# A change to a kernel

A Trainium2 kernel in raw Bass. Each change is traced through the code before it is run; then its result is given, and at the end why.

## The inputs

From the reference program:

~~~python
D_MODEL = 2048
BATCH = 1
SEQ = 256
DEPTH = 1
Q_BLOCK = 128
HEAD_WIDTH = 128
MLA_HEADS = (D_MODEL // 2) // HEAD_WIDTH
MLA_NOPE_DIM = 128
MLA_ROPE_DIM = 64
MLA_V_DIM = 128
MLA_QK_DIM = MLA_NOPE_DIM + MLA_ROPE_DIM
MLA_Q_RANK = 768
MLA_KV_RANK = 512
MLA_WIDTH = MLA_HEADS * MLA_V_DIM
FOX_HEADS = (D_MODEL // 2) // HEAD_WIDTH
FOX_HEAD_DIM = HEAD_WIDTH
FOX_WIDTH = FOX_HEADS * FOX_HEAD_DIM
D_MIX = MLA_WIDTH + FOX_WIDTH
ROPE_THETA = 10000.0
NORM_EPS = 1e-6
IN_SPLITS = (MLA_Q_RANK, MLA_KV_RANK, MLA_ROPE_DIM, MLA_WIDTH,
             FOX_WIDTH, FOX_WIDTH, FOX_WIDTH, FOX_HEADS, FOX_WIDTH)
D_IN = (MLA_Q_RANK + MLA_KV_RANK + MLA_ROPE_DIM + MLA_WIDTH
        + 4 * FOX_WIDTH + FOX_HEADS)
HEAD_DIM = 128
HEADS_PER_GROUP = 4
DILATED_GROUPS = ((128, 1), (512, 4), (2048, 16))
N_ATT_GROUPS = 3
N_ATT_HEADS = N_ATT_GROUPS * HEADS_PER_GROUP
ATT_WIDTH = N_ATT_HEADS * HEAD_DIM
ATT_OUT_WIDTH = HEADS_PER_GROUP * HEAD_DIM
ROPE_DIM = HEAD_DIM // 4
def setup_inputs(seed=0):
    out = dict(first_inputs(seed))
    for name, value in second_inputs(seed + 1).items():
        if name != "x":
            out[name + "_2"] = value
    return out
def setup_inputs(seed=0):
    import zlib
    import numpy as np
    out = dict(_drawn_inputs(seed))
    spreads = {}
    factors = {'g_q_latent': 8.0,
     'g_kv_latent': 5.775,
     'g_post': 3.767,
     'ffn1_norm_2': 3.575,
     'mix_norm_2': 2.919,
     'sg_ln_g_2': 6.772,
     'sg_ln_b_2': 30.933,
     'sg_b_2': 4.781,
     'ffn2_norm_2': 4.054,
     'b_forget': 57.032}
    for name, (base, spread) in spreads.items():
        noise = np.random.default_rng([zlib.crc32(name.encode()), seed]).standard_normal(out[name].shape)
        drawn = base * np.exp(spread * noise) if base else spread * noise
        out[name] = __import__('jax').numpy.asarray(drawn.astype(out[name].dtype))
    for name, factor in factors.items():
        out[name] = (out[name] * factor).astype(out[name].dtype)
    return out
~~~

## The kernel

This version passes the check below. Parts that the changes do not touch are left out, as marked.

~~~python
import itertools
import math
from contextlib import ExitStack
import concourse.bass as bass
from concourse import mybir
F32 = mybir.dt.float32
F32R = mybir.dt.float32r
I32 = mybir.dt.int32
ACT = mybir.ActivationFunctionType
ALU = mybir.AluOpType
AX = mybir.AxisListType
P = 128
D = 2048
SEQ = 256
HALVES = SEQ // P
W = 512
KD = D // P
CHUNKS = D // W
FF = 5632
KF = FF // P
FF_CHUNKS = FF // W
QUAD = 32
QUADS = P // QUAD
TURN = HALVES * W // QUADS
# ... lines 25 to 43 left out
SG_W = SG_GROUPS * P
# ... lines 45 to 49 left out
RING = 4
AHEAD = 3
G_D = KD // TILES
# ... lines 53 to 60 left out
FOURS = 2
FOUR_PARTS = ("four_left", "four_right", "outer", "inner")
def four(k):
    return [(part, k) for part in FOUR_PARTS]
CHUNK_ORDER = ([("left", k) for k in range(2, 7)] + four(0) + [("left", 7), ("right", 2)] + four(1)
               + [("right", k) for k in range(3, G_D)])
CHUNK_GROUPS = len(CHUNK_ORDER)
LAST_FOUR = max(o for o, (kind, _) in enumerate(CHUNK_ORDER) if kind == "inner")
# ... lines 69 to 79 stand in the diff
FFN_TURN = 2
FFN_TURNS = (FF_CHUNKS - 1) // FFN_TURN
# ... lines 82 to 93 left out
DOWN_ORDERS = [down_order(5, 7, 3), down_order(6, 4, 3)]
DOWN_LAST_FOUR = [max(o for o, (kind, _) in enumerate(order) if kind == "inner") for order in DOWN_ORDERS]
# ... lines 96 to 116 left out
CHUNK_LOADS = sum(kind not in SUM_KINDS for kind, _ in CHUNK_ORDER)
FFN_LOADS = sum(kind not in SUM_KINDS for kind, _ in FFN_ORDER)
LOADS_BEFORE = list(itertools.accumulate((kind not in SUM_KINDS for kind in KINDS), initial=0))
def kind_of(m):
    return KINDS[m] if m < ALL_GROUPS else None
# ... lines 122 to 125 left out
    while kind_of(m) in SUM_KINDS or load_index(m) != n:
# ... lines 127 to 133 left out
EX_MIX = EX_X1 + CHUNKS - 1
# ... lines 135 to 160 left out
    for _ in range(4):
# ... lines 162 to 170 left out
def outer_tiles(m):
    left, right = load_index(m) % RING, load_index(m + 1) % RING
    blocks = (TILES * left, TILES * right + 1)
    if blocks[0] < blocks[1]:
        return slice(blocks[0], blocks[1] + 1, blocks[1] - blocks[0]), 0
# ... lines 176 to 182 stand in the diff
        if self.turn is not None and self.adds.get(what):
            v = v + self.turn * (times * self.adds[what] // ring)
        return v
    def loop(self, engine, turns, adds):
        with engine.Fori(0, turns) as i:
            before = dict(self.n)
# ... lines 189 to 194 left out
        self.turn, self.adds = None, {}
def build(nc, x, positions, w_in, w_uq, w_ukv, b_forget, w_out, g_post, ffn1_w_gate_2, ffn1_w_up_2,
# ... lines 197 to 199 left out
    with ctx:
        LINE = 2048
        top = (nc.sbuf_base + LINE - 1) // LINE * LINE
        def place_at(name, shape, dt, offset):
            size = int(np_prod(shape[1:])) * 4
            assert offset + size <= nc.sbuf_usable_end, (name, offset + size, nc.sbuf_usable_end)
            return nc.alloc_sbuf_tensor_at(name, shape, dt, offset=offset), (offset + size + 31) // 32 * 32
        xres, top = place_at("xres", [P, HALVES, D], F32, top)
        act_hi, top = place_at("act_hi", [P, KD, SEQ], F32R, top)
        act_lo, top = place_at("act_lo", [P, KD, SEQ], F32R, top)
        raw, top = place_at("raw", [P, RING, TILES, W], F32, top)
        whi, top = place_at("whi", [P, RING, TILES, W], F32R, top)
        wlo, top = place_at("wlo", [P, RING, TILES, W], F32R, top)
        fix, top = place_at("fix", [P, 544], F32, top)
        ident, mla_mask, tri, inv_freq = fix[:, 0:128], fix[:, 128:384], fix[:, 384:512], fix[:, 512:544]
        gain_rows, top = place_at("gain_rows", [GAIN_ROWS, P], F32, top)
        gains, top = place_at("gains", [P, GAIN_ROWS], F32, top)
        stats, top = place_at("stats", [P, HALVES, 4, 6], F32, top)
        stats2, top = place_at("stats2", [P, HALVES, 4, 6], F32, top)
        moments, top = place_at("moments", [P, len(NORMS), HALVES, 2], F32, top)
        ms, top = place_at("ms", [P, len(NORMS), HALVES], F32, top)
        root, top = place_at("root", [P, len(NORMS), HALVES], F32, top)
        rs, top = place_at("rs", [P, len(NORMS), HALVES], F32, top)
        soft, top = place_at("soft", [P, 4, HALVES], F32, top)
        share, top = place_at("share", [P, 4, HALVES], F32, top)
        spare, top = place_at("spare", [P, HALVES], F32, top)
        ssq, top = place_at("ssq", [P, 3, HALVES], F32, top)
        region = top = (top + LINE - 1) // LINE * LINE
        lat, top = place_at("lat", [P, HALVES, LAT], F32, region)
        kv, top = place_at("kv", [P, HALVES, HEADS * 2 * P], F32, top)
        gpost = kv[:, 0, :]
        gate_tmp = kv[:, 1, 0:HALVES * W].rearrange("p (h n) -> p h n", h=HALVES)
        fox, top = place_at("fox", [P, HALVES, 3 * FOX], F32, top)
        o_sb, top = place_at("o_sb", [P, HALVES, D], F32, top)
        s1 = lat[:, 0, 0:384]
        pos_i, top = place_at("pos_i", [P, HALVES], I32, top)
        pos_f, top = place_at("pos_f", [P, HALVES], F32, top)
        angle, top = place_at("angle", [P, 4, HALVES, ROPE // 2], F32, top)
        krT_even = angle[:].rearrange("p a h d -> p (a h d)")
        forget, top = place_at("forget", [P, 8, HALVES, HEADS], F32, top)
        ncT, top = place_at("ncT", [HEADS, SEQ], F32, top)
        ones, top = place_at("ones", [P, P], F32, top)
        bfb, top = place_at("bfb", [P, HEADS], F32, top)
        q_at = (top + LINE - 1) // LINE * LINE
        q, top = place_at("q", [P, HALVES, HEADS * QK], F32, q_at)
        lat_hi, top = place_at("lat_hi", [P, 10, SEQ], F32R, top)
        lat_lo, top = place_at("lat_lo", [P, 10, SEQ], F32R, top)
        krT_odd_at = top
        o_hi, top = place_at("o_hi", [P, KD, SEQ], F32R, q_at)
        o_lo, top = place_at("o_lo", [P, KD, SEQ], F32R, top)
        nc_rows = [place_at(f"nc_rows{i}", [P, HEADS // 2, SEQ], F32, q_at + (12 + 16 * i) * SEQ * 4)[0] for i in range(2)]
        krT_odd, top = place_at("krT_odd", [P, SEQ], F32, max(top, krT_odd_at))
# ... lines 252 to 254 left out
        CHUNK = HALVES * W
        late = [place_at(f"late{i}", [P, CHUNK], F32, q_at + (12 + 4 * i) * 1024)[0] for i in range(5)]
# ... lines 257 to 264 left out
        fox_turned = o_sb[:, 0, FOX:FOX + CHUNK]
        fox_back = [o_sb[:, 1, FOX:FOX + CHUNK]] * 2 + [late[2][:], fox[:, 0, FOX:FOX + CHUNK]]
# ... lines 267 to 274 stand in the diff
        four_hi, four_lo = (h[:, KF - 4 * FFN_FOURS // TILES:KF, :].rearrange("p k n -> p (k n)").rearrange(
            "p (q i n) -> p q i n", q=FFN_FOURS, i=4) for h in (h_hi, h_lo))
        early_tile = KF - 4 * FFN_FOURS // TILES - W // SEQ
        early_all, _ = place_at("early_all", [P, KF * SEQ // W + 1, W], F32, region + early_tile * SEQ * 4)
        early_sums = early_all[:, 0:KF * SEQ // W + 1:KF * SEQ // W, :]
        down_hi, down_lo = (a[:, KD - 2 * DOWN_FOURS:KD, :].rearrange("p k n -> p (k n)").rearrange(
            "p (q i n) -> p q i n", q=DOWN_FOURS, i=4) for a in (act_hi, act_lo))
        down_raw = h_sb[:].rearrange("p h n -> p (h n)").rearrange("p (q i n) -> p q i n", q=TILES, i=4)
# ... lines 283 to 289 stand in the diff
        merged_at = top
        merged_hi, top = place_at("merged_hi", [P, KD, SEQ], F32R, top)
        merged_lo, top = place_at("merged_lo", [P, KD, SEQ], F32R, top)
        qk2, top = place_at("qk2", [P, HALVES, 2 * ATT_W], F32, region)
        assert top == merged_at
        v2, top = place_at("v2", [P, HALVES, ATT_W], F32, top)
        u2, top = place_at("u2", [P, HALVES, SG_W], F32, top)
        vs2, top = place_at("vs2", [P, HALVES, SG_W], F32, top)
# ... lines 298 to 300 left out
        att_hi, top = place_at("att_hi", [P, PER_GROUP, SEQ], F32R, top)
        att_lo, top = place_at("att_lo", [P, PER_GROUP, SEQ], F32R, top)
        att_o, top = place_at("att_o", [P, HALVES, W], F32, top)
        s2_at = top
        s2, top = place_at("s2", [P, GROUPS_M, 384], F32, top)
        pt2_at = top
        pt2, top = place_at("pt2", [P, GROUPS_M, 384], F32, top)
        qkT2_at = top
        qkT2, top = place_at("qkT2", [P, 2 * SEQ], F32, top)
        wspT, top = place_at("wspT", [P, SG_GROUPS, P], F32, top)
        assert top == qkT2_at + 2 * CHUNK * 4
        merge_hi, _ = place_at("merge_hi", [P, FOURS, 4, P], F32R, qkT2_at)
        merge_lo, _ = place_at("merge_lo", [P, FOURS, 4, P], F32R, qkT2_at + CHUNK * 4)
        qkv_left, _ = place_at("qkv_left", [P, HALVES, W], F32, qkT2_at)
        qkv_right, _ = place_at("qkv_right", [P, HALVES, W], F32, qkT2_at + CHUNK * 4)
        qkv_hi, _ = place_at("qkv_hi", [P, FOURS, 4, P], F32R, s2_at - CHUNK * 4)
        qkv_lo, _ = place_at("qkv_lo", [P, FOURS, 4, P], F32R, pt2_at)
        mfix, top = place_at("mfix", [P, 832], F32, top)
        ln_gb, top = place_at("ln_gb", [P, 3 * HALVES * W], F32, top)
        ln_g, ln_b = ln_gb[:, 0:SG_W], ln_gb[:, SG_W:2 * SG_W]
# ... lines 321 to 327 left out
        mix_turned, _ = place_at("mix_turned", [P, CHUNK], F32, top_of_att + CHUNK * 4)
        turned_s, _ = place_at("turned_s", [P, CHUNK], F32, s2_at)
        back_s, _ = place_at("back_s", [P, CHUNK], F32, pt2_at)
# ... lines 331 to 336 left out
        first_rows, _ = place_at("first_rows", [P, CHUNK], F32, top_of_att)
        flat_vs = vs2[:].rearrange("p h n -> p (h n)")
        mix_back = ([flat_vs[:, i * CHUNK:(i + 1) * CHUNK] for i in range(3)]
# ... lines 340 to 343 left out
        acc = [ctx.enter_context(nc.psum_tensor(f"acc{i}", [P, HALVES, W], F32)) for i in range(2)]
        tr = [ctx.enter_context(nc.psum_tensor(f"tr{i}", [P, W], F32)) for i in range(2)]
        s_ps = ctx.enter_context(nc.psum_tensor("s_ps", [P, W], F32))
        o_ps = ctx.enter_context(nc.psum_tensor("o_ps", [P, W], F32))
        q1, q5, q6, q7 = s_ps, o_ps, tr[0], tr[1]
        def sem(name):
            return ctx.enter_context(nc.semaphore(name))
# ... lines 351 to 359 left out
        acc_free = [sem(f"acc_free{i}") for i in range(2)]
        chunk_ready = sem("chunk_ready")
        chunk_split = sem("chunk_split")
# ... lines 363 to 380 left out
        wsp_in, mfix_in, ln_in, gpost_in, gfinal_in = (sem("wsp_in"), sem("mfix_in"), sem("ln_in"),
# ... lines 382 to 385 left out
        vector_step = sem("vector_step")
        pool_step = sem("pool_step")
# ... lines 388 to 404 stand in the diff
        def _(sp):
            at = Place()
            def load(w, k, col, width=W, extra=None):
                n = load_index(at.n["group"])
# ... lines 409 to 416 stand in the diff
                cols = slice(col, col + main) if isinstance(col, int) else bass.ds(col, main)
                sp.dma_start(raw[:, slot, tiles, 0:main], rows[:, :, cols]).then_inc(raw_in[slot], 16)
# ... lines 419 to 474 left out
            def paired(w, left, right):
# ... lines 476 to 510 left out
        def _(pool):
            nc.gpsimd.memset(ones[:], 1.0).then_inc(ones_ready, 1)
            pool.wait_ge(group_used, G_D)
            pool.dma_start(bfb[:], b_forget[:, :].partition_broadcast(P)).then_inc(bias_in, 16)
            blocks = [d.rearrange("(a j) q r -> q j a r", a=QUADS) for d in turn_dram]
            def exchange(n, left, back, run=TURN):
                pool.wait_ge(turned, n + 1)
                pool.dma_start(turn_dram[n % 2][:, :, 0:run],
                               left.rearrange("p (q r) -> p q r", q=QUADS)).then_inc(turn_left, 16)
                pool.wait_ge(turn_left, 16 * (n + 1))
                if n:
                    pool.wait_ge(turn_landed, 16 * QUADS * n)
                if n == EX_FOX[1]:
                    pool.wait_ge(rows_copied, 4)
                if n == EX_PAIR[0]:
                    pool.wait_ge(rows_copied, 3)
                elif n in EX_PAIR:
                    pool.wait_ge(pair_copied, EX_PAIR.index(n))
                elif n in EX_LATE:
                    pool.wait_ge(pair_copied, PAIRS + EX_LATE.index(n))
# ... lines 531 to 556 stand in the diff
                exchange(EX_FOX[i], fox_turned, fox_back[i])
                exchange(EX_PAIR[i], pair_turned, pair_back, PAIR // QUADS)
            pool.wait_ge(forget_v, 5)
            pool.dma_start(nc_dram, ncT[:]).then_inc(nc_left, 16)
            pool.wait_ge(nc_left, 16)
            for part in range(2):
                pool.dma_start(nc_rows[part][:], nc_dram[part * (HEADS // 2):(part + 1) * (HEADS // 2), :]
                               .partition_broadcast(P)).then_inc(nc_landed, 16)
            for i in range(CHUNKS - 1):
                exchange(EX_LATE[i], late_turned, late_back, PAIR // QUADS)
                exchange(EX_O[i], o_turned, o_back)
            pool.wait_ge(values_done, 2 * HEADS)
            pool.dma_start(gpost[:], g_post[:, :].partition_broadcast(P)).then_inc(gpost_in, 16)
            ffn(FFN_AT[0], EX_FFN1, ffn1_w_gate_2, ffn1_w_up_2, 0)
# ... lines 571 to 586 stand in the diff
            for c in range(SG_W // W):
                cols = slice(c * W, (c + 1) * W)
                pool.wait_ge(ln_centred, c + 1)
                for half in range(HALVES):
# ... lines 591 to 594 left out
                    nc.gpsimd.tensor_tensor(vs2[:, half, cols], vs2[:, half, cols], ln_b[:, cols],
                                            ALU.add).then_inc(ln_done, 1)
# ... lines 597 to 607 left out
            pool.wait_ge(chunk_split, CHUNK_SPLITS)
            pool.dma_start(gfinal[:], final_norm_2[:, :].partition_broadcast(P)).then_inc(gfinal_in, 16)
        @block.tensor
        def _(pe):
            at = Place()
            at.n["post_hi"], chunks_split = POST_HI, [0]
            def groups(count, hi, lo, width=W, opening_from=None, between=None, ends_by_half=0):
                if at.n["unit"] >= 2:
                    pe.wait_ge(acc_free[at.n["unit"] % 2], at.target("unit", 0, 2, 2))
                if at.n["chunk"] and opening_from is None:
                    pe.wait_ge(chunk_split, at.target("chunk"))
                pair = acc[at.n["unit"] % 2]
# ... lines 620 to 652 left out
                for j in range(opens, count - ends_by_half):
# ... lines 654 to 659 left out
                    if opening_from == POST_OPENED and j % 2 == 0:
                        pe.wait_ge(chunk_split, chunks_split[0] + j // 2 + 1)
# ... lines 662 to 680 left out
            def paired(order, hi, lo, comb_hi, comb_lo, ends_by_half=0):
                left, right = acc[at.n["unit"] % 2], acc[(at.n["unit"] + 1) % 2]
                pe.wait_ge(acc_free[at.n["unit"] % 2], at.target("unit", 0, 2, 2))
                pe.wait_ge(chunk_split, at.target("chunk"))
# ... lines 685 to 694 left out
                def products(kind, k, m):
                    if kind == "left":
                        return plain(left, k)
                    if kind == "right":
                        return plain(right, k)
                    if kind == "four_left":
# ... lines 701 to 707 stand in the diff
                opened_banks, uses = [], {}
                for o, (kind, k) in enumerate(order):
                    for bank, _, _, _ in products(kind, k, first_group + o):
                        uses[str(bank)] = o
                right_first = min(o for o, (kind, _) in enumerate(order) if kind in ("right", "four_right"))
                for o, (kind, k) in enumerate(order[:len(order) - ends_by_half]):
                    slot = at.n["group"] % RING
                    terms = products(kind, k, at.n["group"])
                    if kind == "four_left" and k == 0:
                        pe.wait_ge(q_free, at.target("paired", 1))
                    if o == right_first:
                        pe.wait_ge(acc_free[(at.n["unit"] + 1) % 2], at.target("unit", 1, 2, 2))
# ... lines 720 to 797 left out
            def landed(n):
# ... lines 799 to 981 left out
            def ffn(first_one):
# ... lines 983 to 1004 left out
                for i in at.loop(pe, FFN_TURNS, dict(group=FFN_TURN * FFN_CHUNK, unit=2 * FFN_TURN, chunk=FFN_TURN,
                                                     paired=FFN_TURN)):
# ... lines 1007 to 1088 left out
        def _(act):
# ... lines 1090 to 1092 left out
            def split_hi(n):
# ... lines 1094 to 1097 left out
                slot = m % RING
                if kind_of(m) == "early":
# ... lines 1100 to 1109 stand in the diff
                    source = sums_at(m)[kind_of(m) == "inner"]
                else:
# ... lines 1112 to 1116 left out
                    source = raw[:, place % RING, :, :]
                if m >= RING:
                    act.wait_ge(group_used, at.target("group", n + 1 - RING))
                tiles = slice(1, 2) if kind_of(m) == "four_right" else slice(0, TILES)
# ... lines 1121 to 1129 left out
            def paired(order):
# ... lines 1131 to 1139 left out
            def pair():
                return acc[at.n["unit"] % 2], acc_free[at.n["unit"] % 2]
            def chunk_hi(hi, tile, gain=None, tiles=4):
                for b in range(tiles // 2):
                    bank = at.n["job"] % 2
                    act.wait_ge(tr_done, at.target("job", 1))
                    if gain is None:
                        first = tile + 2 * b
# ... lines 1148 to 1219 left out
            def copy_out(dest, cols, norm, width=W):
                unit_ready()
                a, free = pair()
                nc.scalar.activation(dest[:, 0, cols], a[:, 0, 0:width], ACT.Copy,
                                     scale=scaled(norm, 0)).then_inc(free, 1)
            def activate(dest, func, norm):
                unit_ready()
                a, free = pair()
# ... lines 1228 to 1343 left out
            for c in range(4):
                for j in groups(G_D):
# ... lines 1346 to 1351 left out
                    if j == 7:
# ... lines 1353 to 1355 left out
                        a, free = pair()
                        for half in range(HALVES):
                            nc.scalar.activation(gate_tmp[:, half, :], a[:, half, :], ACT.Silu,
                                                 scale=scaled("pre", half)).then_inc(free, 1)
# ... lines 1360 to 1382 left out
            def round_four(dest, source):
                rounded[0] += 1
                act.wait_ge(four_summed, rounded[0])
                nc.scalar.activation(dest, source, ACT.Copy).then_inc(four_rounded, 1)
            def ffn(norm, first_one):
# ... lines 1388 to 1401 left out
                for j in groups(G_D):
                    if j == 2:
                        round_four(four_hi[:, 0:TILES], four_raw)
                    if j == 4:
                        round_four(four_hi[:, TILES:FFN_FOURS], four_raw[:, 0:FFN_FOURS - TILES])
# ... lines 1407 to 1413 stand in the diff
                                turned_hi(h_hi, i * (4 * FFN_TURN) + 4 * turn, h_back[:])
                            if j == FFN_LAST_FOUR:
                                unit_ready()
                                nc.scalar.activation(g_sb[:, 0, :], q1[:], ACT.Copy).then_inc(q1_copied, 1)
                            if j == FFN_LAST_FOUR + 2:
                                act.wait_ge(acc_free[at.n["unit"] % 2], at.target("unit", 0, 2, 2) + 2)
# ... lines 1420 to 1424 left out
                for c in (0, 2):
                    for j in paired(DOWN_ORDERS[c // 2]):
                        if c == 0 and j in (1, 3, 5):
                            if j == 1:
                                act.wait_ge(group_used, DOWN_AT[0 if first_one else 1])
# ... lines 1430 to 1437 stand in the diff
                            unit_ready()
                            nc.scalar.activation(g_sb[:, 0, :], q1[:], ACT.Copy).then_inc(q1_copied, 1)
# ... lines 1440 to 1455 left out
            def q1_out(dest):
                unit_ready()
                nc.scalar.activation(dest[:, 0, :], q1[:], ACT.Copy).then_inc(q1_copied, 1)
# ... lines 1459 to 1537 left out
            for i in at.loop(act, CHUNKS - 1, dict(group=MERGE_GROUPS, unit=4, chunk=1, ready=1, turn=1, paired=1,
                                                   load=CHUNK_LOADS + 8, made=2 * FOURS, gates=2)):
# ... lines 1540 to 1578 left out
        def _(dve):
# ... lines 1580 to 1585 left out
            def split_lo(n):
                m = at.n["group"] + n
                if at.turn is None and m >= ALL_GROUPS:
# ... lines 1589 to 1603 stand in the diff
                target = raw_target(n)
                if at.turn is not None:
                    target = target + at.turn * (16 * at.adds.get("load", at.adds["group"]) // RING)
                dve.wait_ge(raw_in[n % RING], target)
            def outer_sums(m):
                raw_filled(m)
                raw_filled(m + 1)
                dve.wait_ge(lo_ready, at.target("group", m - 1 - at.n["group"]))
# ... lines 1612 to 1621 stand in the diff
                                        ALU.add).then_inc(sums_made, 1)
                at.n["made"] += 1
            def inner_sums(m):
                if at.turn is not None and "gated" in at.adds:
                    dve.wait_ge(turned, at.target("turn", 1))
                dve.wait_ge(sums_made, at.target("made"))
                outer, inner = sums_at(m)
                t1 = outer_tiles(m)[1] if kind_of(m + 2) == "outer" else 0
                sum_settled(nc.vector.tensor_tensor(inner[:, 0, :], outer[:, t1, :],
                                                    raw[:, load_index(m + 1) % RING, 1, :], ALU.add))
                nc.vector.tensor_tensor(inner[:, 1, :], inner[:, 0, :], raw[:, load_index(m) % RING, 1, :],
                                        ALU.add).then_inc(sums_made, 1)
                at.n["made"] += 1
# ... lines 1635 to 1638 left out
            def paired(order):
# ... lines 1640 to 1647 left out
            def combine(hi, lo, x, combined):
# ... lines 1649 to 1656 left out
                nc.vector.tensor_tensor(c3, a12, c6, ALU.add).then_inc(four_summed, 1)
                summed[0] += 1
            def combined_lo(dest_hi, dest_lo, combined):
                dve.wait_ge(four_rounded, summed[0])
                nc.vector.tensor_tensor(dest_lo, combined, dest_hi.bitcast(F32),
                                        ALU.subtract).then_inc(four_ready, 1)
                dve.wait_ge(four_ready, summed[0])
            def sum_settled(instruction):
                at.n["sums"] += 1
                instruction.then_inc(sum_step, 1)
                dve.wait_ge(sum_step, at.target("sums"))
            def fours_out(for_left, for_right):
                unit_ready()
                dve.wait_ge(q1_copied, at.target("paired", 1))
                sum_settled(nc.vector.tensor_tensor(for_right[:, 1, :], q6[:], for_left[:, 0, :], ALU.add))
                sum_settled(nc.vector.tensor_tensor(for_left[:, 1, :], q7[:], for_right[:, 1, :], ALU.add))
# ... lines 1673 to 1682 stand in the diff
                nc.vector.tensor_tensor(parts, acc[(at.n["unit"] + side) % 2][:], parts, ALU.add).then_inc(free, 2)
                dve.wait_ge(free, at.target("unit", side, 2, 2) + 2)
                dve.sem_inc(pair_summed, 1)
# ... lines 1686 to 1694 left out
            def pair():
                return acc[at.n["unit"] % 2], acc_free[at.n["unit"] % 2]
            def chunk_lo(hi, lo, tile, gain=None, tiles=4):
                for b in range(tiles // 2):
                    bank = at.n["job"] % 2
                    dve.wait_ge(tr_hi, at.target("chunk_job", 1))
                    if gain is None:
                        first = tile + 2 * b
# ... lines 1703 to 1716 left out
                dve.sem_inc(chunk_split, 1)
# ... lines 1718 to 1820 left out
            def copy_out(dest, cols, norm, width=W):
                unit_ready()
                a, free = pair()
# ... lines 1824 to 1894 left out
            def add_residual(c, factor):
                unit_ready()
                a, free = pair()
# ... lines 1898 to 1909 left out
                    nc.vector.scalar_tensor_tensor(xres[:, half, own], acc[at.n["unit"] % 2][:, half, cols], factor,
                                                   xres[:, half, own], ALU.mult, ALU.add).then_inc(last_added, 1)
# ... lines 1912 to 2138 left out
            def post_gain(c, half):
                a, free = acc[(20 + c) % 2], acc_free[(20 + c) % 2]
# ... lines 2141 to 2183 left out
            dve.sem_inc(chunk_ready, 1)
# ... lines 2185 to 2194 left out
            def ffn(norm, first_one):
# ... lines 2196 to 2202 left out
                for j in groups(G_D):
# ... lines 2204 to 2208 left out
                    if first_one and j in (5, 6):
                        if j == 5:
                            dve.wait_ge(chunk_ready, at.n["ready"])
# ... lines 2212 to 2217 left out
                def gated():
                    norm_ready(norm)
                    unit_ready()
                    dve.wait_ge(acc_free[(at.n["unit"] - 1) % 2], at.target("unit", -1, 2, 2) + 2)
                    a, free = pair()
                    for half in range(HALVES):
                        last = nc.vector.scalar_tensor_tensor(h_sb[:, half, :], a[:, half, :], scaled(norm, half),
                                                              g_sb[:, half, :], ALU.mult, ALU.mult)
                        last.then_inc(free, 1)
                    dve.wait_ge(free, at.target("unit", 0, 2, 2) + 2)
                    nc.vector.transpose(h_turned[:].rearrange("p (q m i) -> p m q i", q=QUADS, i=QUAD),
                                        h_sb[:].rearrange("p h (k q j) -> p (h k) q j", q=QUADS, j=QUAD)
                                        ).then_inc(turned, 1)
# ... lines 2231 to 2239 stand in the diff
                    for half in range(HALVES):
                        last = nc.vector.scalar_tensor_tensor(h_sb[:, half, :], h_sb[:, half, :], scaled(norm, half),
                                                              g_sb[:, half, :], ALU.mult, ALU.mult)
                    sum_settled(last)
# ... lines 2244 to 2246 left out
                for j in groups(G_D):
                    if j == 1:
                        dve.wait_ge(chunk_split, at.n["chunk"])
                        combine(act_hi[:, 0:2 * TILES, :], act_lo[:, 0:2 * TILES, :], four_x, four_raw)
                        combined_lo(four_hi[:, 0:TILES], four_lo[:, 0:TILES], four_raw)
                        if first_one:
                            dve.sem_inc(q_free, 1)
                    if j == 3:
# ... lines 2255 to 2257 left out
                        combined_lo(four_hi[:, TILES:FFN_FOURS], four_lo[:, TILES:FFN_FOURS],
                                    four_raw[:, 0:FFN_FOURS - TILES])
                    if j == 7:
                        gated()
# ... lines 2262 to 2275 stand in the diff
                                paired_gated()
                next_gain = GAINS["mix"]
                def residual_out(c):
# ... lines 2279 to 2281 left out
                    if not first_one:
                        if c == 0:
                            dve.wait_ge(gfinal_in, 16)
                        dve.wait_ge(chunk_ready, at.n["ready"] + c + 1)
# ... lines 2286 to 2295 left out
                for c in (0, 2):
                    for j in paired(DOWN_ORDERS[c // 2]):
# ... lines 2298 to 2300 left out
                            combine(h_hi[:, 2 * j:2 * j + 4, :], h_lo[:, 2 * j:2 * j + 4, :], down_x, down_raw)
                        if c == 0 and j in (1, 3, 5):
# ... lines 2303 to 2310 stand in the diff
                                turn_out(1)
                        if j == DOWN_LAST_FOUR[c // 2]:
                            fours_out(g_sb, h_sb)
# ... lines 2314 to 2330 left out
            def heads_out(c):
# ... lines 2332 to 2345 left out
                dve.wait_ge(turn_left, 16 * (EX_MIX + c))
                turn_heads(mix_turned[:], rows)
            for j in groups(G_D):
# ... lines 2349 to 2356 left out
                if j == 7:
                    norm_ready("mix")
                    dve.wait_ge(mfix_in, 16)
                    heads_out(0)
                if j == 4:
                    dve.wait_ge(chunk_split, at.n["chunk"] - 3)
                    combine(act_hi[:, 0:2 * FOURS, :], act_lo[:, 0:2 * FOURS, :], qkv_x, qkv_raw)
                if j == 5:
                    combined_lo(qkv_hi[:], qkv_lo[:], qkv_raw)
            for i in range(QKV_PAIRS):
# ... lines 2367 to 2373 stand in the diff
                        pair_out(0, qkv_left[:])
                    if i < 3 and j == LEFT_DONE + 3:
# ... lines 2376 to 2380 left out
            for c in range(6):
                for j in groups(G_D):
# ... lines 2383 to 2390 left out
                    for where, step, h, g in MIX_STEPS:
# ... lines 2392 to 2409 left out
                        elif step == "values":
# ... lines 2411 to 2414 left out
                            if h == PER_GROUP - 1:
                                dve.wait_ge(values_used, at.n["value"])
                                dve.sem_inc(chunk_ready, 1)
                                dve.wait_ge(scores_used, at.n["score"])
# ... lines 2419 to 2457 left out
            def merge_chunk(first_one, i=None, last=False):
# ... lines 2459 to 2476 left out
                for j in groups(2):
                    if j == 1:
# ... lines 2479 to 2483 left out
                        a, free = pair()
# ... lines 2485 to 2489 left out
                for j in groups(6):
# ... lines 2491 to 2495 left out
                    if j == 5:
# ... lines 2497 to 2502 left out
                        a, free = pair()
# ... lines 2504 to 2514 left out
            for i in at.loop(dve, CHUNKS - 2, dict(group=MERGE_GROUPS, unit=4, chunk=1, chunk_job=2, ready=1, turn=1,
                                                   paired=1, sums=FOURS + 4, load=CHUNK_LOADS + 8, made=2 * FOURS,
                                                   gates=2)):
# ... lines 2518 to 2557 left out
def _constants():
# ... lines 2559 to 2568 left out
    for i, d in enumerate(DILATIONS):
        before = (s >= t) if d == 1 else ((t - s) % d == 0)
# ... lines 2571 to 2594 left out
        args.append(nc.dram_tensor(name, a.shape, mybir.dt.from_np(a.dtype), kind="ExternalInput").ap())
# ... lines 2596 to 2599 left out
~~~

## The check

Each version is built for the chip and then run in the instruction-level simulator with its race detector on. The run must end, and the outputs must be finite and agree with the reference within bounds. A version can fail by a data race, a semaphore race, a deadlock, NaN or inf, wrong values, a read of memory that it has not written, or a refusal by the build. The simulator fills memory that was never written with NaN and refuses most reads of bytes that still belong to an earlier tile. The race detector takes semaphore waits and drains, with what follows from them, as order. Queue order serves between TensorE's matmuls and transposes, except in the row-tile case below; on another engine it does not order a compute instruction's write after an earlier compute instruction's read, whatever the distance. It also counts as data races, when nothing orders them, two engines on one PSUM bank and 32-partition quadrant, reads included; two matmuls from different row tiles of one tiling mode into one bank and quadrant; and two Pool instructions in which different Q7 cores both read or both write the same 16 partitions, the cores being counted from each operand's start partition. A wait on an engine's compute instruction covers its earlier compute instructions. Most reads of SBUF or PSUM bytes last written under another tensor's name are refused, padding included.

## Change 1, to the kernel above

~~~diff
--- before.py
+++ after.py
@@ -69,11 +69,11 @@
 TURNED_AT = len(CHUNK_ORDER) - 4
 LEFT_DONE = max(o for o, (kind, _) in enumerate(CHUNK_ORDER) if kind in ("left", "inner"))
 FFN_FOURS = 3
-SUM_KINDS = ("outer", "early", "late", "inner")
+SUM_KINDS = ("outer", "early", "inner")
 def landed_four(k, outer):
     return [(outer if part == "outer" else part, k) for part in FOUR_PARTS]
 FFN_ORDER = ([("left", k) for k in range(3, 7)] + landed_four(0, "early") + [("left", 7)] + four(1) + [("right", 3)]
-             + landed_four(2, "late") + [("right", k) for k in range(4, G_D)])
+             + four(2) + [("right", k) for k in range(4, G_D)])
 FFN_CHUNK = len(FFN_ORDER)
 FFN_LAST_FOUR = max(o for o, (kind, _) in enumerate(FFN_ORDER) if kind == "inner")
 FFN_TURNED_AT = FFN_CHUNK - 3
@@ -176,7 +176,7 @@
     return slice(blocks[1], blocks[0] + 1, blocks[0] - blocks[1]), 1
 class Place:
     def __init__(self):
-        self.n = dict(group=0, unit=0, job=0, chunk=0, ready=0, score=0, value=0, turn=0, paired=0, sums=0, load=0, made=0, gated=0, gates=0, early=0, late=0)
+        self.n = dict(group=0, unit=0, job=0, chunk=0, ready=0, score=0, value=0, turn=0, paired=0, sums=0, load=0, made=0, gated=0, gates=0, early=0)
         self.turn, self.adds = None, {}
     def target(self, what, more=0, times=1, ring=1):
         v = times * ((self.n[what] + more) // ring)
@@ -267,8 +267,8 @@
         fox_rows = [fox[:, 1, 0:CHUNK], fox[:, 0, 0:CHUNK]]
         h_hi, top = place_at("h_hi", [P, KF, SEQ], F32R, region)
         h_lo, top = place_at("h_lo", [P, KF, SEQ], F32R, top)
-        g_sb, top = place_at("g_sb", [P, HALVES, W], F32, top)
-        h_sb, top = place_at("h_sb", [P, HALVES, W], F32, top)
+        gate_and_up, top = place_at("gate_and_up", [P, 2 * HALVES, W], F32, top)
+        g_sb, h_sb = gate_and_up[:, 0:HALVES, :], gate_and_up[:, HALVES:2 * HALVES, :]
         h_turned, h_back = top, top + QUADS * TURN * 4
         h_turned, _ = place_at("h_turned", [P, CHUNK], F32, h_turned)
         h_back, _ = place_at("h_back", [P, CHUNK], F32, h_back)
@@ -283,7 +283,6 @@
         down_x = g_sb[:].rearrange("p h n -> p (h n)").rearrange("p (k n) -> p k n", n=SEQ)
         gfinal, top = place_at("gfinal", [P, D], F32, top)
         four_raw = h_turned[:].rearrange("p (q i n) -> p q i n", q=FOURS, i=4)
-        late_sums = h_turned[:].rearrange("p (t n) -> p t n", n=W)
         four_x = h_sb[:].rearrange("p h n -> p (h n)").rearrange("p (k n) -> p k n", n=SEQ)
         sg_hi, top = place_at("sg_hi", [P, SG_GROUPS, SEQ], F32R, region)
         sg_lo, top = place_at("sg_lo", [P, SG_GROUPS, SEQ], F32R, top)
@@ -388,17 +387,15 @@
         out_a, out_v, out_sent = sem("out_a"), sem("out_v"), sem("out_sent")
         four_summed, four_rounded, four_ready = sem("four_summed"), sem("four_rounded"), sem("four_ready")
         q1_copied, q_free, gate_ready, sum_step = sem("q1_copied"), sem("q_free"), sem("gate_ready"), sem("sum_step")
-        early_in, late_in = sem("early_in"), sem("late_in")
+        early_in = sem("early_in")
         sums_made, pair_scaled, pair_summed = sem("sums_made"), sem("pair_scaled"), sem("pair_summed")
         def sums_at(m):
             if QKV_AT <= m < QKV_AT + QKV_PAIRS * CHUNK_GROUPS:
                 return qkv_left[:], qkv_right[:]
             if MERGE_AT <= m < MERGE_AT + (CHUNKS - 1) * MERGE_GROUPS:
                 return sig_a, sig_g
-            outer = m if kind_of(m) in ("outer", "early", "late") else m - 1
-            if kind_of(m) == "four_left":
-                outer = m + 2
-            return {"early": early_sums, "late": late_sums}.get(kind_of(outer), g_sb[:]), h_sb[:]
+            outer = {"four_left": m + 2, "inner": m - 1}.get(kind_of(m), m)
+            return early_sums if kind_of(outer) == "early" else g_sb[:], h_sb[:]
         block = ctx.enter_context(nc.Block())
         after_ffn1 = FFN_AT[0] + FFN_GROUPS
         @block.sync
@@ -409,8 +406,10 @@
                 slot = n % RING
                 if n >= RING:
                     before = place_of_load(n - RING, at.n["group"])
+                    if kind_of(before) == "four_left":
+                        before += 1
                     sp.wait_ge(lo_ready, at.target("group", before + 1 - at.n["group"]))
-                half_place = kind_of(at.n["group"]) == "four_right" and kind_of(at.n["group"] + 1) in ("early", "late")
+                half_place = kind_of(at.n["group"]) == "four_right" and kind_of(at.n["group"] + 1) == "early"
                 tiles = slice(1, 2) if half_place else slice(0, TILES)
                 rows = w[k * TILES * P:(k + 1) * TILES * P, :].rearrange("(t p) n -> p t n", p=P)[:, tiles, :]
                 main = width - (HEADS if extra is not None else 0)
@@ -531,26 +530,23 @@
                 for quad in range(QUADS):
                     pool.dma_start(back[quad * QUAD:(quad + 1) * QUAD].rearrange("p (a r) -> p a r", a=QUADS),
                                    blocks[n % 2][quad][:, :, 0:run]).then_inc(turn_landed, 16)
-            def landed_sums(dest, landed, w_gate, w_up, k, chunk, use):
+            def landed_sums(w_gate, w_up, k, chunk, use):
                 cols = slice(chunk * W, (chunk + 1) * W)
                 even, odd = slice(2 * k * P, (2 * k + 1) * P), slice((2 * k + 1) * P, (2 * k + 2) * P)
-                pool.dma_start(dest[:, 0, :], w_gate[even, cols]).then_inc(landed, 16)
-                pool.dma_start(dest[:, 1, :], w_up[even, cols]).then_inc(landed, 16)
-                pool.wait_ge(landed, 64 * use + 32)
-                pool.dma_start(dest[:, 0, :], w_up[even, cols], accum_op=ALU.add).then_inc(landed, 16)
-                pool.dma_start(dest[:, 1, :], w_up[odd, cols], accum_op=ALU.add).then_inc(landed, 16)
+                pool.dma_start(early_sums[:, 0, :], w_gate[even, cols]).then_inc(early_in, 16)
+                pool.dma_start(early_sums[:, 1, :], w_up[even, cols]).then_inc(early_in, 16)
+                pool.wait_ge(early_in, 64 * use + 32)
+                pool.dma_start(early_sums[:, 0, :], w_up[even, cols], accum_op=ALU.add).then_inc(early_in, 16)
+                pool.dma_start(early_sums[:, 1, :], w_up[odd, cols], accum_op=ALU.add).then_inc(early_in, 16)
             def ffn(at_group, exchange_at, w_gate, w_up, use):
-                first, third = (next(k for kind, k in FFN_ORDER if kind == outer) for outer in ("early", "late"))
-                early_at = next(o for o, (kind, _) in enumerate(FFN_ORDER) if kind == "early")
+                early_at, first = next((o, k) for o, (kind, k) in enumerate(FFN_ORDER) if kind == "early")
                 pool.wait_ge(group_used, at_group + G_D)
-                landed_sums(early_sums, early_in, w_gate, w_up, first, 1, use)
+                landed_sums(w_gate, w_up, first, 1, use)
                 for i in range(FF_CHUNKS):
                     exchange(exchange_at + i, h_turned[:], h_back[:])
-                    if i + 1 < FF_CHUNKS:
-                        landed_sums(late_sums, late_in, w_gate, w_up, third, i + 1, use + i)
                     if i + 2 < FF_CHUNKS:
                         pool.wait_ge(lo_ready, at_group + 2 * G_D + i * FFN_CHUNK + early_at + 1)
-                        landed_sums(early_sums, early_in, w_gate, w_up, first, i + 2, use + i + 1)
+                        landed_sums(w_gate, w_up, first, i + 2, use + i + 1)
             for i in range(5):
                 exchange(EX_MLA + i, mla_turned[i], mla_back[i])
             for i in range(4):
@@ -571,16 +567,18 @@
             for c in range(CHUNKS - 1):
                 exchange(EX_X1 + c, h_turned[:], h_back[:])
             pool.wait_ge(group_used, after_ffn1)
+            pool.dma_start(mfix[:], mix_fixed).then_inc(mfix_in, 16)
+            pool.wait_ge(chunk_split, 4 + 3 + 4 + 4 + FF_CHUNKS + 3)
             squares = sg_w_2.rearrange("g (a i) (b j) -> b i (g a) j", i=QUAD, j=QUAD)
+            for i in range(6):
+                exchange(EX_MIX + i, mix_turned[:], mix_back[i])
+                if i == 1:
+                    pool.dma_start(ln_g, sg_ln_g_2[:, :].partition_broadcast(P)).then_inc(ln_in, 16)
+                if i == 3:
+                    pool.dma_start(ln_b, sg_ln_b_2[:, :].partition_broadcast(P)).then_inc(ln_in, 16)
             for b in range(QUADS):
                 pool.dma_start(wsp_raw[b * QUAD:(b + 1) * QUAD, :].rearrange("p (m j) -> p m j", j=QUAD),
                                squares[b]).then_inc(wsp_in, 16)
-            pool.dma_start(mfix[:], mix_fixed).then_inc(mfix_in, 16)
-            pool.wait_ge(chunk_split, 4 + 3 + 4 + 4 + FF_CHUNKS + 3)
-            pool.dma_start(ln_g, sg_ln_g_2[:, :].partition_broadcast(P)).then_inc(ln_in, 16)
-            pool.dma_start(ln_b, sg_ln_b_2[:, :].partition_broadcast(P)).then_inc(ln_in, 16)
-            for i in range(6):
-                exchange(EX_MIX + i, mix_turned[:], mix_back[i])
             pool.wait_ge(ln_in, 32)
             n = 0
             exchange(EX_HEADS, mix_turned[:], head_back)
@@ -701,7 +699,7 @@
                         return [block(q1[:], 0, 2 * k, 0), block(left[:, 0, :], 0, 2 * k + 1, 1)]
                     if kind == "four_right":
                         return [combined(right[:, 0, :], k, 0, 1)]
-                    if kind in ("outer", "early", "late"):
+                    if kind in ("outer", "early"):
                         t1 = outer_tiles(m - 2)[1] if kind == "outer" else 0
                         return [combined(q5[:], k, 1, t1), combined(q7[:], k, 3, 1 - t1)]
                     return [combined(q6[:], k, 2, 0), block(left[:, 1, :], 1, 2 * k + 1, 1)]
@@ -1100,10 +1098,6 @@
                     at.n["early"] += 1
                     act.wait_ge(early_in, at.target("early", 0, 64))
                     source = early_sums
-                elif kind_of(m) == "late":
-                    at.n["late"] += 1
-                    act.wait_ge(late_in, at.target("late", 0, 64))
-                    source = late_sums
                 elif kind_of(m) in ("outer", "inner"):
                     at.n["made"] += 1
                     act.wait_ge(sums_made, at.target("made"))
@@ -1407,7 +1401,7 @@
                 at.n["turn"] = EX_FFN1 if first_one else EX_FFN2
                 for i in at.loop(act, FFN_TURNS, dict(group=FFN_TURN * FFN_CHUNK, unit=2 * FFN_TURN, chunk=FFN_TURN,
                                                       turn=FFN_TURN, paired=FFN_TURN, load=FFN_TURN * FFN_LOADS,
-                                                      made=FFN_TURN * (FFN_FOURS + 1), early=FFN_TURN, late=FFN_TURN)):
+                                                      made=FFN_TURN * (2 * FFN_FOURS - 1), early=FFN_TURN)):
                     for turn in range(FFN_TURN):
                         for j in paired(FFN_ORDER):
                             if j == FFN_TURNED_AT:
@@ -1430,8 +1424,8 @@
                             round_four(down_hi[:, j - 1:j + 1], down_raw)
                         if c == 0 and j == 8:
                             turned_hi(h_hi, KF - 4, h_back[:])
-                        if first_one and c and j in (4, DOWN_LAST_FOUR[1] + 2):
-                            done = 0 if j == 4 else 1
+                        if first_one and c and j in (3, DOWN_LAST_FOUR[1] + 2):
+                            done = 0 if j == 3 else 1
                             turned_hi(act_hi, 4 * done, h_back[:], next_gain + 4 * done)
                             at.n["ready"] += 1
                         if j == DOWN_LAST_FOUR[c // 2]:
@@ -1589,15 +1583,13 @@
                     return
                 width = LAT2 if LAT2_FIRST <= m < LAT2_END else W
                 slot = m % RING
-                sums_next = kind_of(m + 1) == "four_left"
-                if sums_next:
-                    outer_sums(m + 1)
                 tiles = slice(1, 2) if kind_of(m) == "four_right" else slice(0, TILES)
                 dve.wait_ge(hi_ready, at.target("group", n + 1))
                 nc.vector.tensor_tensor(wlo[:, slot, tiles, 0:width], split_source(m)[:, tiles, 0:width],
                                         whi[:, slot, tiles, 0:width].bitcast(F32), ALU.subtract).then_inc(lo_ready, 1)
-                if sums_next:
-                    inner_sums(m + 1)
+                if kind_of(m) == "four_left":
+                    outer_sums(m)
+                    inner_sums(m)
             raw_blocks = raw[:].rearrange("p s t n -> p (s t) n")
             def raw_filled(m):
                 n = load_index(m)
@@ -1612,10 +1604,6 @@
                 if kind_of(m + 2) == "early":
                     at.n["early"] += 1
                     dve.wait_ge(early_in, at.target("early", 0, 64))
-                    return
-                if kind_of(m + 2) == "late":
-                    at.n["late"] += 1
-                    dve.wait_ge(late_in, at.target("late", 0, 64))
                     return
                 nc.vector.tensor_tensor(sums_at(m)[0], raw_blocks[:, outer_tiles(m)[0], :],
                                         raw[:, load_index(m + 1) % RING, 0, :].unsqueeze(1).to_broadcast([P, TILES, W]),
@@ -1673,10 +1661,17 @@
                 sum_settled(nc.vector.tensor_tensor(for_right[:, 0, :], q5[:], for_right[:, 1, :], ALU.subtract))
                 sum_settled(nc.vector.tensor_tensor(for_right[:, 1, :], q5[:], for_left[:, 1, :], ALU.subtract))
                 dve.sem_inc(q_free, 1)
-            def left_out(for_left):
+            def chunk_fours_out():
                 unit_ready()
-                nc.vector.tensor_tensor(for_left, acc[at.n["unit"] % 2][:], for_left,
-                                        ALU.add).then_inc(acc_free[at.n["unit"] % 2], 2)
+                left, free = pair()
+                dve.wait_ge(q1_copied, at.target("paired", 1))
+                sum_settled(nc.vector.tensor_tensor(h_sb[:, 0, :], q6[:], g_sb[:, 0, :], ALU.add))
+                sum_settled(nc.vector.tensor_tensor(h_sb[:, 1, :], q7[:], h_sb[:, 0, :], ALU.add))
+                nc.vector.tensor_tensor(g_sb[:], left[:], gate_and_up[:, 0:4:3, :], ALU.add).then_inc(free, 2)
+                dve.wait_ge(free, at.target("unit", 0, 2, 2) + 2)
+                sum_settled(nc.vector.tensor_tensor(h_sb[:], q5[:].unsqueeze(1).to_broadcast([P, HALVES, W]), h_sb[:],
+                                                    ALU.subtract))
+                dve.sem_inc(q_free, 1)
             def pair_out(side, parts):
                 unit_ready()
                 free = acc_free[(at.n["unit"] + side) % 2]
@@ -2231,9 +2226,7 @@
                 def paired_gated():
                     unit_ready()
                     right = (at.n["unit"] + 1) % 2
-                    for half in range(HALVES):
-                        nc.vector.tensor_tensor(h_sb[:, half, :], acc[right][:, half, :], h_sb[:, half, :],
-                                                ALU.add).then_inc(acc_free[right], 1)
+                    nc.vector.tensor_tensor(h_sb[:], acc[right][:], h_sb[:], ALU.add).then_inc(acc_free[right], 2)
                     dve.wait_ge(acc_free[right], at.target("unit", 1, 2, 2) + 2)
                     dve.wait_ge(gate_ready, at.target("gated", 1))
                     at.n["gated"] += 1
@@ -2262,14 +2255,13 @@
                 at.n["turn"] = EX_FFN1 if first_one else EX_FFN2
                 for i in at.loop(dve, FFN_TURNS, dict(group=FFN_TURN * FFN_CHUNK, unit=2 * FFN_TURN, chunk=FFN_TURN,
                                                       chunk_job=2 * FFN_TURN, turn=FFN_TURN, paired=FFN_TURN,
-                                                      sums=FFN_TURN * (FFN_FOURS + 4 + 1), load=FFN_TURN * FFN_LOADS,
-                                                      gated=FFN_TURN, made=FFN_TURN * (FFN_FOURS + 1),
-                                                      early=FFN_TURN, late=FFN_TURN)):
+                                                      sums=FFN_TURN * (FFN_FOURS + 3 + 1), load=FFN_TURN * FFN_LOADS,
+                                                      gated=FFN_TURN, made=FFN_TURN * (2 * FFN_FOURS - 1),
+                                                      early=FFN_TURN)):
                     for turn in range(FFN_TURN):
                         for j in paired(FFN_ORDER):
                             if j == FFN_LAST_FOUR:
-                                fours_out(g_sb, h_sb)
-                                left_out(g_sb[:])
+                                chunk_fours_out()
                             if j == FFN_TURNED_AT:
                                 turned_lo(h_hi, h_lo, i * (4 * FFN_TURN) + 4 * turn, h_back[:])
                             if j == FFN_CHUNK - 1:
@@ -2303,8 +2295,8 @@
                             combined_lo(down_hi[:, j - 1:j + 1], down_lo[:, j - 1:j + 1], down_raw)
                         if c == 0 and j == 8:
                             turned_lo(h_hi, h_lo, KF - 4, h_back[:])
-                        if first_one and c and j in (4, DOWN_LAST_FOUR[1] + 2):
-                            done = 0 if j == 4 else 1
+                        if first_one and c and j in (3, DOWN_LAST_FOUR[1] + 2):
+                            done = 0 if j == 3 else 1
                             turned_lo(act_hi, act_lo, 4 * done, h_back[:], next_gain + 4 * done)
                             at.n["ready"] += 1
                             if not done:
@@ -2367,7 +2359,7 @@
                 for j in paired(CHUNK_ORDER):
                     if i and j == 0:
                         dve.wait_ge(pair_scaled, 2 * i)
-                    if 0 < i < 3 and j == 3:
+                    if 0 < i < 3 and j == 0:
                         heads_out(2 * i)
                     if j == LAST_FOUR:
                         fours_out(qkv_left, qkv_right)
~~~

### Trace

1. The hunks, in order.
- 69: "late" leaves `SUM_KINDS`; the third FFN four becomes `four(2)`, an "outer". `FFN_CHUNK` and `FFN_LOADS` keep their values.
- 176: the `late` counter goes.
- 267: `g_sb` and `h_sb` become views of one tensor, `gate_and_up` [P,4,W].
- 283, 388: `late_sums` and `late_in` go; `sums_at` is rewritten.
- 409: SP's `lo_ready` target rises by one when the slot's last user was a "four_left".
- 531: `landed_sums` serves `early_sums` only.
- 571: Pool order becomes `mfix`, the `chunk_split` wait, six exchanges with `ln_g`/`ln_b` loads after i=1 and i=3, then `wsp_raw`.
- 701, 1100, 1612: "late" branches go.
- 1407, 2262: loop adds `made` 4→5 per chunk, `sums` 8→7.
- 1430, 2303: `j` 4→3.
- 1589: `outer_sums`/`inner_sums` move to after the four_left's own `split_lo`.
- 1673: `chunk_fours_out` replaces `fours_out` plus `left_out` in the FFN loop (q5, q6, q7, `acc`).
- 2231: one add with `then_inc(..., 2)`.
- 2367: `heads_out(2*i)` moves from j=3 to j=0.

2. Space and names. `gate_and_up` takes 4·512·4 = 8192 bytes, the same as two 4096-byte tensors, so later offsets hold. `down_raw`, `down_x` and `four_x` are views of the new views, so writer and reader carry one name. `gate_and_up[:, 0:4:3, :]` has a free step of 1536 elements, inside one row and far below 32768.

3. `sums_at`. Four_left maps to m+2, inner to m−1, an outer to itself, as before. The tuple parses as `(early_sums if … else g_sb[:], h_sb[:])`. The mapping is unchanged.

4. Counts. FFN_ORDER positions: left 0–3; four 0 at 4–7 (early at 6); left 8; four 1 at 9–12; right 13; four 2 at 14–17; rights 18–21. `made` per chunk: three inner plus two outer = 5 = `2*FFN_FOURS-1`, on ACT and DVE alike. `sums`: three in `inner_sums`, three in `chunk_fours_out`, one in `paired_gated` = 7 = `FFN_FOURS+3+1`. Loads: 22 groups less 6 sum kinds = 16, a multiple of RING. `early_at` = 6 and `first` = 0, as before. All agree.

5. Raw ring. Is raw(m) overwritten while the sums still read it? With m a four_left, the sums now read raw(m) after `split_lo(m)` has raised `lo_ready` to m+1. The old target, before+1 = m+1, would not cover them. The new `before += 1` waits for m+2, raised by `split_lo(m+1)`, which follows both sums on DVE and so covers them. The slot of four_right m+1 waits for the same m+2. Can it lock? The held load is four loads after m, a group later than m+3, while `split_lo(m+1)` and the sums ahead of it on DVE need no raw load beyond those of m and m+1. No cycle forms.

6. Reuse of the sum buffers. `outer_sums(m)` waits `lo_ready >= m-1`. With back-to-back fours (`four(0)` then "left" 7 separates them in CHUNK_ORDER; position 13 separates 12 and 14), the earlier inner sits at m−2 and raises `lo_ready` to m−1. For four 2, m=14: the read of `g_sb` at group 11 and of `h_sb` at group 12 are covered by target 13. ACT's reads precede these through `hi_ready`. If a DOWN order puts two fours adjacent, `split_lo(m)` now lies between with only m−1 waited; likely fours are not adjacent there.

7. Later placement against other writers of `g_sb`/`h_sb`. The sums move one group later, still ahead of `split_hi(m+2)` where m+2 is an "outer", which waits `sums_made`; an "early" waits `early_in`, and there the inner's `split_hi(m+3)` is the one that waits `sums_made`. `split_hi(m+1)` does not need them. In the FFN chunk the first four_left is at 4; `inner_sums` keeps `dve.wait_ge(turned, at.target("turn", 1))`, which orders its `h_sb` write after the previous transpose. The turn counter moves near `FFN_TURNED_AT` = 19, far from the fours. Four 0 still avoids `g_sb`; four 1 wrote it already. How `paired` interleaves hooks with splits is left out (lines 1640–1647).

8. New `g_sb` use by four 2. DVE writes `g_sb` at split 14; ACT reads it at split 16, DVE at split 16. ACT then writes `g_sb[:, 0, :]` from q1 at j=17 after `unit_ready()`. PE finishing group 17 needs wlo(16), so DVE's read has completed by then. The DOWN orders use the same chain, and it rests on PE's signal, which follows `lo_ready`. `half_place` is now false for four 2, so both tiles load and `outer_sums` finds tile 0 of raw(m+1).

9. Values in `chunk_fours_out`. Old: h1=q6+g0=A; g1=q7+A=B; h0=q5−A; h1=q5−B; g=left+g. New: h0=A; h1=q7+h0=B; g = left + blocks {0,3} = (g0, B); h = q5 − (A, B). Results match.

10. Ordering there. The first two adds are settled. The third reads h1 and writes g; block 0 is in place at equal positions, and output block 1 does not overlap input block 3. The fourth overwrites h1, which the third read: `dve.wait_ge(free, at.target("unit", 0, 2, 2) + 2)` closes it, the same form as `pair_out`. Each new instruction has one PSUM input, which the Trainium skill's page "PSUM — Partial Sum Buffer" sets as the limit. A broadcast input already appears in `outer_sums`; here it is a PSUM read with step 0, element-aligned. `q_free` rises after the settled q5 read. ACT's wait at j=19 on the same `acc_free` target covers the g write. Whether `left_out` bumped a counter: its printed body holds none, and `unit_ready()` is called once instead of twice; its body is left out.

11. `paired_gated`: one read of both banks, increment 2, total unchanged.

12. Pool order. `mfix` now comes first; DVE waits `mfix_in` before `heads_out(0)`, so exchanges can start. `ln_in` still totals 32 before `pool.wait_ge(ln_in, 32)`, and both loads stay after the `chunk_split` wait. `wsp_raw` now loads after exchange 5. A deadlock would need a `wsp_in` consumer ahead of `heads_out(5)`; those lines are left out. The later load could also overwrite an alias in use, but the placement of `wsp_raw` is left out.

13. `heads_out(2*i)` at j=0. It follows `dve.wait_ge(pair_scaled, 2 * i)`, the signal for the previous pair's scaled output, and `turn_left` guards `mix_turned`. `heads_out(2i−1)` at `LEFT_DONE + 3` of the previous pair comes earlier, so order holds. At j=3 versus j=4 in the down pass, `turned_hi`/`turned_lo` move together; the exchange they need is started by `turn_out(0)`, whose place is left out, and `act_hi` tiles 0–3 are disjoint from `down_hi` at the top tiles.

14. Weighing. No printed line yields a certain fault. The riskiest new access is SP's refill of raw(m) against the moved sums, closed by `before += 1`; next is the h1 overwrite, closed by the `free` wait. Residual risk lies in unseen lines: the `wsp_raw` timing and the j=3 move, as a race or a deadlock. The forecast is a pass.

Verdict before the run: it passes the check (chance of passing: 66 in 100).

### Result

The version passed the check. It also gave the right result on a Trainium2 chip.

## Why change 1 passed

A near version read memory that it had not written, or went out of bounds:

~~~text
RuntimeError: Attempt to read data for sbuf tensor gate_and_up_100 (id: 57) accessed memory that's potentially conflicting with
  - g_sb_94 (line 206, 
~~~

From that version to this one:

~~~diff
--- before.py
+++ after.py
@@ -268,7 +268,6 @@
         h_hi, top = place_at("h_hi", [P, KF, SEQ], F32R, region)
         h_lo, top = place_at("h_lo", [P, KF, SEQ], F32R, top)
-        gate_at = top
-        g_sb, top = place_at("g_sb", [P, HALVES, W], F32, top)
-        h_sb, top = place_at("h_sb", [P, HALVES, W], F32, top)
+        gate_and_up, top = place_at("gate_and_up", [P, 2 * HALVES, W], F32, top)
+        g_sb, h_sb = gate_and_up[:, 0:HALVES, :], gate_and_up[:, HALVES:2 * HALVES, :]
         h_turned, h_back = top, top + QUADS * TURN * 4
         h_turned, _ = place_at("h_turned", [P, CHUNK], F32, h_turned)
@@ -285,5 +284,4 @@
         gfinal, top = place_at("gfinal", [P, D], F32, top)
         four_raw = h_turned[:].rearrange("p (q i n) -> p q i n", q=FOURS, i=4)
-        gate_and_up, _ = place_at("gate_and_up", [P, 2 * HALVES, W], F32, gate_at)
         four_x = h_sb[:].rearrange("p h n -> p (h n)").rearrange("p (k n) -> p k n", n=SEQ)
         sg_hi, top = place_at("sg_hi", [P, SG_GROUPS, SEQ], F32R, region)
~~~

The most fragile new access is the third add in `chunk_fours_out`: `nc.vector.tensor_tensor(g_sb[:], left[:], gate_and_up[:, 0:4:3, :], ALU.add)`. It reads blocks 0 and 3 in one operand. ACT wrote block 0 as `g_sb[:, 0, :]` from `q1`, and DVE wrote block 3 as `h_sb[:, 1, :]`.

The deciding rule is the checker's, and the message shows it at work: most reads of bytes last written under another tensor's name are refused, this one among them.

The near version allocated `g_sb` and `h_sb` as tensors of their own and laid a third, `gate_and_up`, over the same 8192 bytes at `gate_at`. No printed line writes under that third name. The message reports a read of `gate_and_up_100` in conflict with `g_sb_94`. It names no instruction, but `gate_and_up` is new in this change, so all its uses stand in the diffs, and in the near version this add is the only access through it.

The passing version allocates `gate_and_up` once and takes `g_sb, h_sb = gate_and_up[:, 0:HALVES, :], gate_and_up[:, HALVES:2 * HALVES, :]`. Every write then carries the name that is read. Addresses are the same in both versions, so the fault is one of naming; no run of the near version on a chip is shown.

Order is kept by `q1_copied` and `sum_settled` before the add, and by the wait on `free` before block 3 is overwritten.

The trace in hindsight. The forecast was right. Step 2 came nearest: it said "writer and reader carry one name" of `down_raw`, `down_x` and `four_x`, but of the deciding read `gate_and_up[:, 0:4:3, :]` it checked only the step, and step 14 ranked other accesses as riskier. Step 3's "The mapping is unchanged" holds for the index only: four 2 now gets `g_sb` in place of `late_sums`, as step 8 says.

Step 6 is false for `CHUNK_ORDER`: "the earlier inner sits at m−2". There `four(0)` ends at position 8, "left" 7 and "right" 2 follow, and `four(1)` starts at 11, so the inner sits at m−3; the wait still covers it.

Left-out lines or guesses carried step 4 (`G_D`), step 6 (DOWN orders), step 7 (`paired`, the turn counter), steps 8 and 10 (`unit_ready`), step 12 (`wsp_raw`) and step 13 (`heads_out(2i−1)`, `turn_out(0)`, `DOWN_FOURS`). The pass settles the doubts on the later `wsp_raw` load and the j=3 move.

To carry over. When one operand is made to span two neighbouring SBUF buffers, check that the bytes it reads were last written through the tensor it reads through, for example by making both buffers views of that tensor; a new one laid over separate tensors that are written under their own names does not do.
